# A change to a kernel

A Trainium2 kernel in raw Bass. Each change is traced through the code before it is run; then its result is given, and at the end why.

## The inputs

From the reference program:

~~~python
D_MODEL = 1024
BATCH = 1
SEQ = 256
DEPTH = 1
CTX_LEN = 256
GRID_W = 64
NORM_EPS = 1e-6
SGU_WIDTH = 1024
SGU_GROUPS = 8
SGU_GROUP_DIM = SGU_WIDTH // SGU_GROUPS
CHUNK = 128
TINY_DIM = 64
ATTN_BLOCK = 128
ROPE_BASE = 10000.0
NA_HEADS = 16
NA_HEAD_DIM = 32
NA_WIDTH = NA_HEADS * NA_HEAD_DIM
NA_ROWS = 8
NA_COLS = 16
N_EXPERTS = 64
TOP_K = 8
EXPERT_FF = 256
SHARED_FF = 256
ROUTE_SCALE = 2.5
EXPERT_BLOCK = 128
COL_U = 0
COL_V = COL_U + SGU_WIDTH
COL_TQ = COL_V + SGU_WIDTH
COL_TK = COL_TQ + TINY_DIM
COL_TV = COL_TK + TINY_DIM
COL_NQ = COL_TV + TINY_DIM
COL_NK = COL_NQ + NA_WIDTH
COL_NV = COL_NK + NA_WIDTH
COL_GA = COL_NV + NA_WIDTH
COL_GB = COL_GA + D_MODEL
IN_WIDTH = COL_GB + D_MODEL
DEPTH_2 = 2
HEAD_DIM = 64
SB_HEADS = 8
MOBA_HEADS = 8
SB_WIDTH = SB_HEADS * HEAD_DIM
MOBA_WIDTH = MOBA_HEADS * HEAD_DIM
SB_Q_BLOCK = 128
MOBA_BLOCK = 256
MOBA_TOPK = 3
MOBA_Q_CHUNK = 128
ROPE_THETA = 500000.0
ROPE_DIM = HEAD_DIM // 4
LN_EPS = 1e-5
def setup_inputs(seed=0):
    out = dict(first_inputs(seed))
    for name, value in second_inputs(seed + 1).items():
        if name != "x":
            out[name + "_2"] = value
    return out
def setup_inputs(seed=0):
    import zlib
    import numpy as np
    out = dict(_drawn_inputs(seed))
    spreads = {}
    factors = {'b_in': 4.1, 'sgu_ln_b': 8.0, 'na_rpb': 21.678}
    for name, (base, spread) in spreads.items():
        noise = np.random.default_rng([zlib.crc32(name.encode()), seed]).standard_normal(out[name].shape)
        drawn = base * np.exp(spread * noise) if base else spread * noise
        out[name] = __import__('jax').numpy.asarray(drawn.astype(out[name].dtype))
    for name, factor in factors.items():
        out[name] = (out[name] * factor).astype(out[name].dtype)
    return out
~~~

## The kernel

This version passes the check below. Parts that the changes do not touch are left out, as marked.

~~~python
from contextlib import ExitStack
import numpy as np
import concourse.bass as bass
from concourse import mybir
ALU = mybir.AluOpType
ACT = mybir.ActivationFunctionType
AX_X = mybir.AxisListType.X
F32 = mybir.dt.float32
U32 = mybir.dt.uint32
I32 = mybir.dt.int32
P = 128
D = 1024
S = 256
TT = S // P
KT = D // P
CTX = 256
GRID_W = 64
ROWS = S // GRID_W
NORM_EPS = 1e-6
LN_EPS = 1e-5
GROUPS = 8
TINY = 64
NH, NDH = 16, 32
NW = NH * NDH
NA_ROWS, NA_COLS = 8, 16
E = 64
TOP_K = 8
FF = 256
ROUTE_SCALE = 2.5
CAP = 80
XB = 4
ROUND = 3
COL_U, COL_V, COL_TQ = 0, D, 2 * D
COL_NQ = COL_TQ + 3 * TINY
COL_NK, COL_NV = COL_NQ + NW, COL_NQ + 2 * NW
COL_GA = COL_NQ + 3 * NW
COL_GB = COL_GA + D
L2 = 2
H2, DH2 = 8, 64
W2 = H2 * DH2
ROPE2 = DH2 // 4
DFF = 2816
FT = DFF // P
ALPHA = (2 * L2) ** 0.25
CHUNK = 512
MASKED = -1e30
SLOTS = 9
SLOT = 2048
ARENA = 30464
DR = 6
CONST = {}
_at = 0
for _name, _n in [("ident", P), ("ones", P), ("past01", P), ("future", P), ("own_future", P),
                  ("window", GRID_W), ("zeros", S), ("tcos", TT * 32), ("tsin", TT * 32),
                  ("pcos", TT * 8), ("psin", TT * 8), ("earlier", P), ("slot", CAP), ("expert", E), ("token", TT)]:
    CONST[_name] = (_at, _n)
    _at += _n
N_CONST = _at
def constants():
    c = np.zeros((P, N_CONST), np.float32)
    def put(name, value):
        at, n = CONST[name]
        c[:, at:at + n] = np.asarray(value, np.float32).reshape(P, n)
    q, k = np.arange(P)[:, None], np.arange(P)[None, :]
    put("ident", q == k)
    put("ones", np.ones((P, P)))
    put("past01", k < q)
    put("future", np.where(k <= q, 0.0, MASKED))
    put("own_future", np.where(k < q, 0.0, MASKED))
    cq, ck = (np.arange(P) % GRID_W)[:, None], np.arange(GRID_W)[None, :]
    start = np.clip(cq - NA_COLS // 2, 0, GRID_W - NA_COLS)
    put("window", np.where((ck >= start) & (ck < start + NA_COLS), 0.0, MASKED))
    put("earlier", q < k)
    put("slot", np.broadcast_to(np.arange(1, CAP + 1), (P, CAP)))
# ... lines 75 to 89 left out
    def __init__(self, slots):
        self.slots = list(slots)
        self.at = 0
        self.count = {s: 0 for s in self.slots}
        self.place = {}
        self.owner = {s: None for s in self.slots}
        self.before = {}
        self.in_loop = None
        self.iterations = {}
    def take(self, key):
        s = self.slots[self.at % len(self.slots)]
        assert key not in self.place, key
        self.place[key] = (s, self.count[s], 0)
        self.before[key] = [self.owner[s]] if self.owner[s] is not None else []
        self.owner[s] = key
        self.count[s] += 1
        self.at += 1
        if self.in_loop is not None:
            self.in_loop[1].append(key)
    def loop(self):
        self.in_loop = (self.at, [], dict(self.count), dict(self.owner))
# ... lines 111 to 123 left out
HEAD = [2 * j + side for side in range(P // DH2) for j in range(H2 * DH2 // P)]
ITEMS = [(t, h, CHUNK // (P * (t + 1)), P * (t + 1))
         for t in range(TT) for h in range(0, H2, CHUNK // (P * (t + 1)))]
NI = len(ITEMS)
LAST_OF_TILE = [max(i for i, it in enumerate(ITEMS) if it[0] == t) for t in range(TT)]
NA_STEPS = TT * NH
def plan():
    main, long, hold = Ring([0, 1, 2]), Ring([3, 4, 5, 6]), Ring([7])
    units = Ring(range(SLOTS))
    freed_by, sources, order = {}, {}, []
    def unit(key, job, *source):
        units.take(key)
        freed_by[key] = job
        sources[key] = source
        order.append(key)
    def chunk(key, job, *source):
        for half in range(2):
            unit(key + (half,), job, "rows", *source, half)
# ... lines 142 to 213 left out
    for t in range(TT):
        main.take(("rk", t))
    main.take(("cnt", 0))
    for i in range(2):
        hold.take(("ix", i))
# ... lines 219 to 226 left out
    def expert_step(which, down_which, turn):
        if which is not None:
            unit(("eg", which), ("gu", which), "expert", "w_e_gate")
            unit(("eu", which), ("gu", which), "expert", "w_e_up")
            main.take(("gu", which))
        if turn is not None:
            for half in range(2):
                main.take(("gT", turn, half))
        if down_which is not None:
            unit(("ed", down_which), ("yd", down_which, 1), "expert", "w_e_down")
            for n in range(2):
                long.take(("yd", down_which, n))
# ... lines 239 to 293 left out
        for t in range(TT):
            long.take(("fd", n, t))
    for pair in range(FT // 2 + 1):
        if pair < FT // 2:
            unit(("fg", pair), ("fg", 2 * pair + 1), "ff", "w_ffn_gate_2", pair * FF)
            unit(("fu", pair), ("fg", 2 * pair + 1), "ff", "w_ffn_up_2", pair * FF)
            for f in (2 * pair, 2 * pair + 1):
                main.take(("fg", f))
        if pair:
            d = pair - 1
            after = ("fg", 2 * (d + 2)) if d + 2 < FT // 2 else ("fd", 0, 0) if d + 2 == FT // 2 else ("fd", 1, 1)
            unit(("fd", d), after, "down", "w_ffn_down_2", d * FF)
    for r in (main, long, hold, units):
        r.end_loop(L2)
    banks = {**main.place, **long.place, **hold.place}
    return banks, units, freed_by, sources, order
FILL_NAMES = [("qm", 0), ("km", 0), ("vm", 0), ("gs", 0), ("gs", 1), ("gm", 0), ("gm", 1)]
FILLERS = [(name, n, t) for name, n in FILL_NAMES for t in range(TT)]
LAYER_KEYS = ("l_in", "bs", "bm", "l_wo", "fg", "fu", "fd")
DVE_STEPS_PER_LAYER = 104
def build(nc, a):
    banks, units, freed_by, sources, order = plan()
    ctx = ExitStack()
    with ctx:
        def sb(name, *dims, dt=F32):
            return ctx.enter_context(nc.sbuf_tensor(name, [P, *dims], dt))
        sems = {}
        def sem(name):
            if name not in sems:
                sems[name] = ctx.enter_context(nc.semaphore(name))
            return sems[name]
        psum = [ctx.enter_context(nc.psum_tensor(f"bank{b}", [P, CHUNK], F32)) for b in range(8)]
        bank_full = [sem(f"bank_full{b}") for b in range(8)]
        bank_free = [sem(f"bank_free{b}") for b in range(8)]
        landed = [sem(f"weights_landed{s}") for s in range(SLOTS)]
        ring = sb("weight_ring", SLOTS, SLOT)
        const = sb("const", N_CONST)
        x = sb("x", TT, D)
        cols = sb("cols", 440)
        arena = sb("arena", ARENA)
        token_of = sb("token_of", E + 1, dt=U32)
        token_now = sb("token_now", ROUND, dt=U32)
        row_of = sb("row_of", TT * TOP_K, dt=U32)
        top_e = sb("top_e", TT * TOP_K, dt=U32)
        counts = sb("counts", E + 1, dt=I32)
        def k(name, *dims):
            at, n = CONST[name]
            v = const[:, at:at + n]
            return v
        class Columns:
            def __init__(self):
                self.at = 0
            def take(self, n):
                self.at += n
                assert self.at <= 440
                return cols[:, self.at - n:self.at]
        cc = Columns()
        c_col = cc.take(2 * KT)
        sc_col = cc.take(2 * KT)
        ada_b = cc.take(48)
        mod = cc.take(96)
        gain = cc.take(2 * KT)
        mixA = cc.take(2 * KT)
        in_b = cc.take(8)
        bs = cc.take(GROUPS)
        small = cc.take(64)
        cols_na = cc.take(NA_STEPS), cc.take(NA_STEPS)
        mbn, mbs = cc.take(TT * H2), cc.take(TT * H2)
        w_of, pos_of, row_f = (cc.take(TT * TOP_K) for _ in range(3))
        lnm, lnv = cc.take(2 * TT), cc.take(2 * TT)
        def area(at, *dims):
            n = int(np.prod(dims))
            assert at + n <= ARENA
            v = arena[:, at:at + n]
            if len(dims) == 2:
                return v.rearrange("p (a b) -> p a b", b=dims[1])
            if len(dims) == 3:
                return v.rearrange("p (a b c) -> p a b c", b=dims[1], c=dims[2])
            return v
        posb = area(0, NH, DR, GRID_W)
        ga, gb, mg = area(0, TT, D), area(2048, TT, D), area(4096, TT, D)
        hT = area(6144, KT, 2 * S)
        oaT, mT = area(6144, KT, S), area(8192, KT, S)
        xn, cn = area(10240, TT, D), area(12288, TT, D)
        v_, u_ = xn, cn
        nqT, nkT, nv = area(14336, 4, S), area(15360, 4, 2 * S), area(17408, 4, NW)
        rows = area(14336, 4, D)
        pr, prT = area(19456, 2, CHUNK), area(20480, 2, CHUNK)
        junk = area(19456, 2048)
# ... lines 383 to 396 left out
        rt_b = area(7680, E)
        score, biased, rep_, wt = (area(7744 + 128 * i, TT, E) for i in range(4))
        top = area(8256, TT, 8)
        pos = area(8272, TT, E)
        over = area(8400, TT, E)
# ... lines 402 to 412 left out
        gates = area(10240, 2, TT, D)
        o = area(14336, 2, TT, W2)
        oT = area(16384, 2, 4 * S)
        lmg, lmT = area(18432, TT, D), area(20480, KT, S)
        ln = area(22528, 4, D)
        es, rw, wT_ = area(26624, 2, CHUNK), area(27648, 2, CHUNK), area(28672, 2, CHUNK)
        rope = area(29696, 4, 128)
        fh = area(2048, FT, S)
        silu = area(26624, 2, S)
        def bank(key):
            return psum[banks[key][0]]
        def wait_bank(eng, key, it=0):
            b, n, per = banks[key]
            if n or per:
                eng.wait_ge(bank_free[b], n + it * per)
        def wait_full(eng, key, it=0):
            b, n, per = banks[key]
            eng.wait_ge(bank_full[b], n + 1 + it * per)
        def wait_out(eng, key, it=0):
            b, n, per = banks[key]
            eng.wait_ge(bank_free[b], n + 1 + it * per)
        def full(ins, key):
            ins.then_inc(bank_full[banks[key][0]], 1)
        def out(ins, key):
            ins.then_inc(bank_free[banks[key][0]], 1)
        def wait_around(eng, first, key, it):
            wait_out(eng, first)
            b, n, per = banks[key]
            assert n + 1 > per
            eng.wait_ge(bank_free[b], n + 1 - per + it * per)
        def wait_weights(eng, key, it=0):
            s, n, per = units.place[key]
            eng.wait_ge(landed[s], 16 * (n + 1 + it * per))
        def w(key, rows_, cols_):
            s = units.place[key][0]
            return ring[:, s, 0:rows_ * cols_].rearrange("p (k n) -> p k n", n=cols_)
        pieces = [(COL_TQ, 3 * TINY, ("tiny", 3)), (COL_NV, CHUNK, ("nv", 3))]
        for name, col in (("v", COL_V), ("u", COL_U), ("ga", COL_GA), ("gb", COL_GB)):
            for n in range(2):
                pieces.append((col + n * CHUNK, CHUNK, (name, n, 1)))
        piece_of = {p[2][:-1]: i for i, p in enumerate(pieces)}
        def wait_piece(eng, i):
            eng.wait_ge(sem(f"bias_landed{i % 2}"), 16 * (i // 2 + 1))
        block = ctx.enter_context(nc.Block())
        def overflow(eng, body):
            eng.wait_ge(sem("counts_ready"), 1)
            most = eng.value_load(counts[0:1, E:E + 1], min_val=0, max_val=S)
            with eng.If(most > CAP):
                done = eng.alloc_register(f"over_done_{eng.engine.name}")
                eng.reg_mov(done, 0)
                with eng.Fori(0, E) as e:
                    n = eng.value_load(counts[0:1, bass.ds(e, 1)], min_val=0, max_val=S)
                    with eng.If(n > CAP):
                        body(e, eng.snap(done, min_val=0, max_val=E - 1))
                        eng.reg_add(done, done, 1)
        @block.sync
        def _(sp):
            def load(key, it=0):
                s = units.place[key][0]
                for before in units.before[key]:
                    back = before[0] == "previous iteration"
                    job = freed_by[before[1] if back else before]
                    at = (it - 1) if back else it
                    if not back and units.iterations.get(before) != units.iterations.get(key):
                        at = units.iterations.get(before, 1) - 1
                    b, n, per = banks[job]
                    if back:
                        assert n + 1 > per, (key, job)
                    sp.wait_ge(bank_full[b], n + 1 + at * per)
                    if not isinstance(at, int):
                        sp.sem_inc(sem("slots_freed"), 1)
                kind, *src = sources[key]
                if kind == "rows":
                    name, col, half = src
                    m = a[name][it] if name.endswith("_2") else a[name]
                    dst = w(key, 4, CHUNK)
                    view = m[half * CHUNK:(half + 1) * CHUNK, col:col + CHUNK]
                elif kind == "half":
                    name, col = src
                    m = a[name][it] if name.endswith("_2") else a[name]
                    dst, view = w(key, 4, CHUNK), m[:, col:col + CHUNK]
                elif kind == "tiny":
                    dst, view = w(key, KT, 3 * TINY), a["w_in"][:, COL_TQ:COL_NQ]
                elif kind == "ff":
                    name, col = src
                    m = a[name][it] if name.endswith("_2") else a[name]
                    dst, view = w(key, KT, FF), m[:, col:col + FF]
                elif kind == "down":
                    name, row = src
                    m = a[name][it] if name.endswith("_2") else a[name]
                    dst, view = w(key, 2, D), m[row:row + FF, :]
                else:
                    which = key[1]
                    e = it if it is not None else 0
                    if which == "last":
                        e = E - 1
                    elif which == "first":
                        e = 0
                    else:
                        e = it * ROUND + which + (0 if src[0] == "w_e_down" else 1)
                    view = a[src[0]][e].rearrange("(p k) n -> p k n", p=P)
                    dst = w(key, 2, D) if src[0] == "w_e_down" else w(key, KT, FF)
                    sp.dma_start(dst, view).then_inc(landed[s], 16)
                    return
                sp.dma_start(dst, view.rearrange("(k p) n -> p k n", p=P)).then_inc(landed[s], 16)
            def is_expert(key):
                return key[0] in ("eg", "eu", "ed")
            sp.dma_start(x[:, :, :], a["x"].rearrange("(t p) d -> p t d", p=P)).then_inc(sem("x_landed"), 16)
            sp.dma_start(cn, a["ctx"].rearrange("(t p) d -> p t d", p=P)).then_inc(sem("ctx_landed"), 16)
            for key in order:
                if key[0] not in LAYER_KEYS and (not is_expert(key) or key[1] == "first"):
                    load(key)
            with sp.Fori(0, (E - 1) // ROUND) as it:
                for key in order:
                    if is_expert(key) and key[1] in range(ROUND):
                        load(key, it)
            load(("ed", "last"))
            def loads(e, done):
                sp.wait_ge(sem("over_tensor"), 6 * done + 1)
                for j, (name, rows_, cols_) in enumerate((("w_e_gate", KT, FF), ("w_e_up", KT, FF), ("w_e_down", 2, D))):
                    sp.dma_start(ring[:, j, :].rearrange("p (k n) -> p k n", n=cols_),
                                 a[name][e].rearrange("(k p) n -> p k n", p=P)).then_inc(sem("over_landed"), 16)
            overflow(sp, loads)
            with sp.Fori(0, L2) as layer:
                for key in order:
                    if key[0] in LAYER_KEYS:
                        load(key, layer)
            sp.wait_ge(sem("x_new"), TT + 2 * TT * L2)
            sp.dma_start(a["out"].rearrange("(t p) d -> p t d", p=P), x[:, :, :]).then_inc(sem("stored"), 16)
            sp.wait_ge(sem("stored"), 16)
        @block.gpsimd
        def _(pool):
            def bcast(name, at, n):
                return bass.AP(tensor=a[name].tensor, offset=at, ap=[[0, P], [1, n]])
            s = sem("small_landed")
            pool.dma_start(c_col, a["c_cols"]).then_inc(s, 16)
            pool.dma_start(ada_b, a["b_ada_cols"]).then_inc(s, 16)
            pool.dma_start(gain, a["gains"]).then_inc(s, 16)
            pool.dma_start(in_b, a["b_in_cols"]).then_inc(s, 16)
            pool.dma_start(bs, a["b_s_cols"]).then_inc(s, 16)
            pool.dma_start(const[:, :], a["consts"]).then_inc(s, 16)
            for i, (col, n, _) in enumerate(pieces[:2]):
                pool.dma_start(bias[:, i, 0:n], bcast("b_in", col, n)).then_inc(sem(f"bias_landed{i}"), 16)
            width = 2 * NA_COLS - 1
            table = NH * (2 * NA_ROWS - 1) * width
            pool.dma_start(a["rpb_copies"], bass.AP(tensor=a["na_rpb"].tensor, offset=0, ap=[[0, GRID_W], [1, table]]))\
                .then_inc(sem("copies_stored"), 16)
            pool.wait_ge(sem("copies_stored"), 16)
            for half in range(2):
                first = NA_ROWS - 1 - (TT - 1) * 2 - half
                for r in range(DR):
                    pool.dma_start(
                        posb[half * GRID_W:(half + 1) * GRID_W, :, r, :],
                        bass.AP(tensor=a["rpb_copies"].tensor, offset=(first + r) * width + NA_COLS - 1,
                                ap=[[table - 1, GRID_W], [(2 * NA_ROWS - 1) * width, NH], [1, GRID_W]]),
                    ).then_inc(sem("posb_landed"), 16)
            pool.dma_start(ln_g, bcast("sgu_ln_g", 0, D)).then_inc(sem("sgu_landed"), 16)
            pool.dma_start(ln_b, bcast("sgu_ln_b", 0, D)).then_inc(sem("sgu_landed"), 16)
            pool.dma_start(wsT, a["w_sT"]).then_inc(sem("sgu_landed"), 16)
            pool.dma_start(w_tiny[0:TINY, :], a["tiny_w_o"]).then_inc(sem("sgu_landed"), 16)
            pool.wait_ge(s, 16 * 6)
            pool.wait_ge(sem("posb_landed"), 16 * 2 * DR)
            flat = posb.rearrange("p h r c -> p (h r) c")
            nc.gpsimd.tensor_tensor(flat, flat, k("window").unsqueeze(1).to_broadcast([P, NH * DR, GRID_W]),
                                    ALU.add).then_inc(sem("posb_ready"), 1)
            for i, (col, n, _) in enumerate(pieces):
                if i >= 2:
# ... lines 580 to 587 left out
            def gather(e, slot):
                nc.gpsimd.tensor_copy(token_now[0:CAP, slot:slot + 1], token_of[0:CAP, bass.ds(e, 1)])\
                    .then_inc(sem("token_now_ready"), 1)
                pool.wait_ge(sem("token_now_ready"), e + 1)
                pool.sem_inc(sem("gathers_begun"), 1)
                nc.gpsimd.indirect_dma_start(
                    out=xg[0:CAP, slot, :], out_offset=None, in_=a["h2_rows"],
                    in_offset=bass.IndirectOffsetOnAxis(ap=token_now[0:CAP, slot:slot + 1], axis=0),
                ).then_inc(sem(f"gathered{slot}"), 16)
            pool.wait_ge(sem("h2_stored"), 16)
# ... lines 598 to 612 left out
            for i in range(TT * TOP_K):
                if i >= 4:
                    pool.wait_ge(sem("row_added"), i - 3)
                nc.gpsimd.indirect_dma_start(
                    out=back[:, i % 4, :], out_offset=None, in_=a["expert_rows"].rearrange("e c d -> (e c) d"),
                    in_offset=bass.IndirectOffsetOnAxis(ap=row_of[:, i:i + 1], axis=0),
                ).then_inc(sem(f"returned{i % 4}"), 16)
            with pool.Fori(0, L2) as layer:
                pool.wait_ge(sem("x_new"), TT + 2 * TT * layer)
                for j, name in enumerate(("ln_mix_g_2", "ln_mix_b_2", "ln_ffn_g_2", "ln_ffn_b_2")):
                    row = a[name][layer]
                    pool.dma_start(ln[:, j, :], row.partition_broadcast(P)).then_inc(sem("ln_landed"), 16)
        def wait_weights_of_item(eng, i, it):
            if i < NI:
                eng.wait_ge(sem("stick_weights"), NI * it + i + 1)
            else:
                wait_out(eng, ("sc", i), it)
        @block.tensor
        def _(pe):
            mm = nc.tensor.matmul
            def turn(dst, src, m=P):
                return nc.tensor.transpose(dst, src, k("ident")[0:m, 0:m])
            def turns(key, pieces_, it=0):
                wait_bank(pe, key, it)
                for j, src in enumerate(pieces_):
                    last = turn(bank(key)[0:src.shape[1], j * P:(j + 1) * P], src)
                full(last, key)
            def turn_tiles(key, src, g, it=0):
                turns(key, [src[:, t, (2 * g + j) * P:(2 * g + j + 1) * P] for j in range(2) for t in range(TT)], it)
            def token_major(key, left, t, units_, kts, it=0, cols_=CHUNK, done=True):
                wait_bank(pe, key, it)
                n = 0
                for uk in units_:
                    wait_weights(pe, uk, it)
                    wv = w(uk, kts, cols_)
                    for j in range(kts):
                        last = mm(bank(key)[:, 0:cols_], left[:, n, t * P:(t + 1) * P], wv[:, j, :],
                                  start=(n == 0), stop=(n == kts * len(units_) - 1))
                        n += 1
                full(last, key)
            def feature_major(key, right, tokens, units_, fts, it=0):
                wait_bank(pe, key, it)
                for s_, f in enumerate(fts):
                    for n in range(KT):
                        uk = units_[n // 4]
                        if s_ == 0 and n % 4 == 0:
                            wait_weights(pe, uk, it)
                        last = mm(bank(key)[:, s_ * tokens:(s_ + 1) * tokens],
                                  w(uk, 4, CHUNK)[:, n % 4, f * P:(f + 1) * P], right[:, n, 0:tokens],
                                  start=(n == 0), stop=(n == KT - 1))
                full(last, key)
            def both(key):
                return [key + (0,), key + (1,)]
            def modulation(job, chunks):
                wait_bank(pe, job)
                for i, n in enumerate(chunks):
                    for u in both(("ada", n)):
                        wait_weights(pe, u)
                    for f in range(4):
                        for kt in range(KT):
                            at = 2 * (4 * i + f)
                            last = mm(bank(job)[:, at:at + 2], w(("ada", n, kt // 4), 4, CHUNK)[:, kt % 4, f * P:(f + 1) * P],
                                      sc_col[:, 2 * kt:2 * kt + 2], start=(kt == 0), stop=(kt == KT - 1))
                full(last, job)
# ... lines 677 to 804 left out
            def gate_up(key, right, gk, uk, f, f_in_unit, it=0):
                wait_bank(pe, key, it)
                for j, unit_key in enumerate((gk, uk)):
                    wait_weights(pe, unit_key, it)
                    for kt in range(KT):
                        last = mm(bank(key)[:, j * S:(j + 1) * S], w(unit_key, KT, FF)[:, kt, f_in_unit * P:(f_in_unit + 1) * P],
                                  right[:, kt, :], start=(kt == 0), stop=(kt == KT - 1))
                full(last, key)
            pe.wait_ge(sem("chosen"), TT)
            for t in range(TT):
# ... lines 815 to 818 left out
                full(last, ("rk", t))
            wait_bank(pe, ("cnt", 0))
            for t in range(TT):
                last = mm(bank(("cnt", 0))[:, 0:E], k("ones"), rep_[:, t, :], start=(t == 0), stop=(t == TT - 1))
            full(last, ("cnt", 0))
            for i, batches in enumerate((range(1), range(1, E // XB))):
                wait_bank(pe, ("ix", i))
# ... lines 826 to 849 left out
            def turn_rows(which, slot, it=0):
                for half in range(2):
                    key = ("gT", which, half)
                    wait_bank(pe, key, it)
                    for j in range(4):
                        src = xg[0:CAP, slot, :].rearrange("c (p k) -> c k p", k=KT)[:, 4 * half + j, :]
                        last = turn(bank(key)[:, j * CAP:(j + 1) * CAP], src, CAP)
                    full(last, key)
            def expert_hidden(which, slot, it=0):
                key = ("gu", which)
                wait_bank(pe, key, it)
                for j, u in enumerate(("eg", "eu")):
                    wait_weights(pe, (u, which), it)
                    wv = w((u, which), KT, FF).rearrange("p k (m f) -> p k f m", f=2)
                    for f in range(2):
                        at = (2 * j + f) * CAP
                        for kt in range(KT):
                            last = mm(bank(key)[:, at:at + CAP], wv[:, kt, f, :], xgT[:, slot, kt * CAP:(kt + 1) * CAP],
                                      start=(kt == 0), stop=(kt == KT - 1))
                full(last, key)
            def expert_down(which, slot, it=0):
                wait_weights(pe, ("ed", which), it)
                for n in range(2):
                    key = ("yd", which, n)
                    wait_bank(pe, key, it)
                    for f in range(2):
                        last = mm(bank(key)[0:CAP, :], hid[:, slot, f * CAP:(f + 1) * CAP],
                                  w(("ed", which), 2, D)[:, f, n * CHUNK:(n + 1) * CHUNK], start=(f == 0), stop=(f == 1))
                    full(last, key)
            pe.wait_ge(sem("gathered0"), 16)
            turn_rows("first", 0)
            for half in range(2):
                wait_out(pe, ("gT", "first", half))
            expert_hidden("first", 0)
            pe.wait_ge(sem("gathered1"), 16)
            turn_rows("second", 1)
            with pe.Fori(0, (E - 1) // ROUND) as it:
                for j in range(ROUND):
                    for half in range(2):
                        if j:
                            wait_out(pe, ("gT", j - 1, half), it)
                        else:
                            wait_around(pe, ("gT", "second", half), ("gT", ROUND - 1, half), it)
                    expert_hidden(j, (j + 1) % ROUND, it)
                    s_ = (j + 2) % ROUND
                    pe.wait_ge(sem(f"gathered{s_}"), 16 * (it + (2 if s_ < 2 else 1)))
                    turn_rows(j, s_, it)
                    if j:
                        wait_out(pe, ("gu", j - 1), it)
                    else:
                        wait_around(pe, ("gu", "first"), ("gu", ROUND - 1), it)
                    expert_down(j, j, it)
            wait_out(pe, ("gu", ROUND - 1), (E - 1) // ROUND - 1)
            expert_down("last", 0)
            def products(e, done):
                pe.wait_ge(sem("over_landed"), 48 * (done + 1))
                pe.wait_ge(sem("over_vector"), 6 * done + 1)
                for f in range(2):
                    for j in range(2):
                        wv = ring[:, j, :].rearrange("p (k n) -> p k n", n=FF)
                        for kt in range(KT):
                            last = mm(psum[f][:, j * S:(j + 1) * S], wv[:, kt, f * P:(f + 1) * P], h2T[:, kt, :],
                                      start=(kt == 0), stop=(kt == KT - 1))
                    last.then_inc(sem("over_tensor"), 1)
                pe.wait_ge(sem("over_vector"), 6 * done + 3)
                wv = ring[:, 2, :].rearrange("p (k n) -> p k n", n=D)
                for n in range(2):
                    for t in range(TT):
                        for f in range(2):
                            last = mm(psum[2 + 2 * n + t][:, :], ffs[:, f, t * P:(t + 1) * P],
                                      wv[:, f, n * CHUNK:(n + 1) * CHUNK], start=(f == 0), stop=(f == 1))
                        last.then_inc(sem("over_tensor"), 1)
            for n in range(2):
                wait_out(pe, ("yd", "last", n))
            pe.sem_inc(sem("over_tensor"), 1)
            overflow(pe, products)
            with pe.Fori(0, L2) as layer:
                pe.wait_ge(sem("x_new"), TT + 2 * TT * layer)
                for g in range(4):
                    turn_tiles(("l_xT", g), x, g, layer)
                for g in range(4):
                    wait_out(pe, ("l_xT", g), layer)
                for name in ("qs", "ks"):
                    for p in range(2):
                        feature_major((name, p), xT, S, both(("l_in", name)), (2 * p, 2 * p + 1), layer)
                for t in range(TT):
                    token_major(("vs", t), xT, t, both(("l_in", "vs")), 4, layer)
                for name in ("qs", "ks", "vs"):
                    for p in range(2):
                        wait_out(pe, (name, p), layer)
                for i in range(2 * NI + 2):
                    if i < 2 * NI:
                        b = i // NI
                        if i == NI:
                            for name in ("qmT", "kmT"):
                                for p in range(2):
                                    wait_out(pe, (name, p), layer)
                            for t in range(TT):
                                wait_out(pe, ("vm", 0, t), layer)
                        t, h0, nh, keys = ITEMS[i % NI]
# ... lines 950 to 1029 left out
        def _(act):
            A = nc.scalar.activation
# ... lines 1032 to 1101 left out
            def silus(job, it=0):
                for f in range(2):
                    wait_full(act, (job, f), it)
                    A(act_ff[:, f, :], bank((job, f))[:, 0:S], ACT.Silu).then_inc(sem("silu_done"), 1)
# ... lines 1106 to 1108 left out
            def rows_out(which, slot, it=0):
                wait_full(act, ("gT", which, 0), it)
                out(A(xgT[:, slot, 0:4 * CAP], bank(("gT", which, 0))[:, 0:4 * CAP], ACT.Copy), ("gT", which, 0))
            def silu_of(which, slot, it=0):
                wait_full(act, ("gu", which), it)
                A(sil[:, slot, :], bank(("gu", which))[:, 0:2 * CAP], ACT.Silu).then_inc(sem("sil_done"), 1)
            def output(which, slot, it, row):
                act.wait_ge(sem(f"rows_stored{slot}"), 16 * (it + 1))
                wait_full(act, ("yd", which, 0), it)
                out(A(ys[0:CAP, slot, 0:CHUNK], bank(("yd", which, 0))[0:CAP, :], ACT.Copy), ("yd", which, 0))
                for n in range(2):
                    wait_out(act, ("yd", which, n), it)
                act.dma_start(a["expert_rows"][row], ys[0:CAP, slot, :]).then_inc(sem(f"rows_stored{slot}"), 16)
            for s_ in range(ROUND):
                act.sem_inc(sem(f"rows_stored{s_}"), 16)
            rows_out("first", 0)
            silu_of("first", 0)
# ... lines 1126 to 1131 left out
            output("last", 0, (E - 1) // ROUND, E - 1)
            def silus_over(e, done):
                for f in range(2):
                    act.wait_ge(sem("over_tensor"), 6 * done + 2 + f)
                    A(act_ff[:, f, :], psum[f][:, 0:S], ACT.Silu).then_inc(sem("over_scalar"), 1)
            overflow(act, silus_over)
            act.wait_ge(sem("sums3"), 1)
            A(small[:, 34:36], small[:, 32:34], ACT.Sqrt).then_inc(sem("roots3"), 1)
# ... lines 1140 to 1204 left out
        def _(dve):
            V = nc.vector
            own = sem("vector_step")
            count = [0, 0, 0]
            def step(ins, it=0):
                ins.then_inc(own, 1)
                count[0] += 1
                return ins
            def settle(it=None):
                dve.wait_ge(own, count[0] if it is None else count[0] + it * count[2])
            def rms(src, at, slot):
                for t in range(TT):
                    step(V.tensor_tensor_reduce(junk[:, 0:D], src[:, t, :], src[:, t, :], 1.0 / D, NORM_EPS,
                                                ALU.mult, ALU.add, small[:, at + t:at + t + 1]))
                    settle()
# ... lines 1220 to 1235 left out
            def add_bias(key, f0, nf):
                out(V.tensor_tensor(m3[:, f0:f0 + nf, :], bank(key)[:, 0:2 * nf].rearrange("p (f w) -> p f w", w=2),
                                    ada_b[:, f0:f0 + nf].unsqueeze(2).to_broadcast([P, nf, 2]), ALU.add), key)
                wait_out(dve, key)
# ... lines 1240 to 1254 left out
            def biased_out(key, dst, n=CHUNK, lo=0):
                wait_full(dve, key)
                i = piece_of[key[:-1]]
                wait_piece(dve, i)
                out(V.tensor_tensor(dst, bank(key)[:, lo:n], bias[:, i % 2, lo:n], ALU.add), key)
# ... lines 1260 to 1275 left out
                def table(name):
                    tab = k(name)[:, t * 32:(t + 1) * 32].rearrange("p (a f) -> p a f", f=16)
                    return tab
# ... lines 1279 to 1301 left out
            def na_out(t):
                dve.wait_ge(sem("na_summed"), NH * (t + 1))
                step(V.reciprocal(cols_na[1][:, t * NH:(t + 1) * NH], cols_na[1][:, t * NH:(t + 1) * NH]))
                settle()
                out(V.tensor_tensor(ob[:, t, :].rearrange("p (h d) -> p h d", d=NDH),
                                    bank(("nO", t))[:, :].rearrange("p (h d) -> p h d", d=NDH),
                                    cols_na[1][:, t * NH:(t + 1) * NH].unsqueeze(2).to_broadcast([P, NH, NDH]),
                                    ALU.mult), ("nO", t))
# ... lines 1310 to 1411 left out
                    wait_out(dve, ("wo", n, t))
                    step(V.tensor_tensor(x[:, t, c], x[:, t, c], ga[:, t, c], ALU.add))
            settle()
            for t in range(TT):
                last = V.tensor_tensor_reduce(junk[:, 0:D], x[:, t, :], x[:, t, :], 1.0 / D, NORM_EPS,
                                              ALU.mult, ALU.add, small[:, 24 + t:25 + t])
                if t == 0:
                    step(last)
                    settle()
            last.then_inc(sem("sums2"), 1)
            dve.wait_ge(sem("roots2"), 1)
            step(V.reciprocal(small[:, 26:28], small[:, 26:28]))
            settle()
            for t in range(TT):
                step(V.scalar_tensor_tensor(out=h2[:, t, :], in0=x[:, t, :], scalar=small[:, 26 + t:27 + t],
                                            in1=rows[:, 2, :], op0=ALU.mult, op1=ALU.mult))
                settle()
                V.tensor_tensor(h2[:, t, :], h2[:, t, :], rows[:, 3, :], ALU.add).then_inc(sem("h2_ready"), 1)
            dve.wait_ge(sem("router_landed"), 32)
            for t in range(TT):
                wait_out(dve, ("rt", t))
                step(V.tensor_tensor(biased[:, t, :], score[:, t, :], rt_b, ALU.add))
                settle()
                step(V.max(top[:, t, :], biased[:, t, :]))
                settle()
                step(V.match_replace(rep_[:, t, :], top[:, t, :], biased[:, t, :], MASKED))
                settle()
                step(V.tensor_tensor(rep_[:, t, :], rep_[:, t, :], biased[:, t, :], ALU.not_equal))
                settle()
                step(V.tensor_tensor_reduce(wt[:, t, :], rep_[:, t, :], score[:, t, :], 1.0, 0.0, ALU.mult, ALU.add,
                                            small[:, 28 + t:29 + t]))
                settle()
                step(V.reciprocal(small[:, 30 + t:31 + t], small[:, 28 + t:29 + t]))
                settle()
                step(V.tensor_scalar(wt[:, t, :], wt[:, t, :], small[:, 30 + t:31 + t], ROUTE_SCALE, ALU.mult, ALU.mult))
                V.max_index(top_e[:, t * TOP_K:(t + 1) * TOP_K], top[:, t, :], biased[:, t, :]).then_inc(sem("chosen"), 1)
            dve.wait_ge(sem("chosen"), TT)
            for t in range(TT):
                wait_full(dve, ("rk", t))
                out(V.scalar_tensor_tensor(out=pos[:, t, :], in0=bank(("rk", t))[:, 0:E], scalar=1.0, in1=rep_[:, t, :],
                                           op0=ALU.add, op1=ALU.mult), ("rk", t))
            wait_full(dve, ("cnt", 0))
            step(V.tensor_reduce(small[:, 36:37], bank(("cnt", 0))[:, 0:E], AX_X, ALU.max))
            out(V.tensor_copy(counts[:, 0:E], bank(("cnt", 0))[:, 0:E]), ("cnt", 0))
            step(V.memset(token_of[:, :], 0))
            settle()
            V.tensor_copy(counts[:, E:E + 1], small[:, 36:37]).then_inc(sem("counts_ready"), 1)
            for t in range(TT):
                wait_out(dve, ("rk", t))
            def onehots(b):
                for t in range(TT):
                    if b >= ROUND and b - ROUND >= 1:
                        dve.wait_ge(sem("onehot_used"), b - ROUND)
                    elif b == ROUND:
                        dve.wait_ge(sem("slots_found"), 1)
                    V.tensor_tensor(onehot[:, b % ROUND, t * XB * CAP:(t + 1) * XB * CAP].rearrange("p (e c) -> p e c", e=XB),
                                    k("slot").unsqueeze(1).to_broadcast([P, XB, CAP]),
                                    pos[:, t, XB * b:XB * (b + 1)].unsqueeze(2).to_broadcast([P, XB, CAP]),
                                    ALU.is_equal).then_inc(sem("onehot_ready"), 1)
            onehots(0)
            dve.wait_ge(sem("slots_found"), 1)
            out(V.tensor_copy(token_of[0:CAP, 0:XB], bank(("ix", 0))[0:CAP, 0:XB]), ("ix", 0))
            for b in range(1, E // XB):
                onehots(b)
            dve.wait_ge(sem("slots_found"), 2)
            out(V.tensor_copy(token_of[0:CAP, XB:E], bank(("ix", 1))[0:CAP, XB:E]), ("ix", 1))
            for f in range(2):
                dve.wait_ge(sem("silu_done"), f + 1)
                out(V.tensor_tensor(ffs[:, f, :], act_ff[:, f, :], bank(("shg", f))[:, S:2 * S], ALU.mult), ("shg", f))
            for t in range(TT):
                at = t * TOP_K
                step(V.tensor_copy(row_f[:, at:at + TOP_K], top_e[:, at:at + TOP_K]))
                step(V.tensor_scalar(over[:, t, :], pos[:, t, :], float(CAP), None, ALU.is_gt))
            settle()
            for t in range(TT):
                step(V.tensor_tensor(over[:, t, :], over[:, t, :], wt[:, t, :], ALU.mult))
                for j in range(TOP_K):
                    at = t * TOP_K + j
                    for src, dst in ((pos, pos_of), (wt, w_of)):
                        step(V.scalar_tensor_tensor(out=biased[:, t, :],
                                                    in0=k("expert"), scalar=row_f[:, at:at + 1], in1=src[:, t, :],
                                                    op0=ALU.is_equal, op1=ALU.mult, accum_out=dst[:, at:at + 1]))
                        settle()
            step(V.scalar_tensor_tensor(out=row_f, in0=row_f, scalar=float(CAP), in1=pos_of, op0=ALU.mult, op1=ALU.add))
            step(V.tensor_scalar(pos_of, pos_of, float(CAP), None, ALU.is_le))
            settle()
            step(V.tensor_tensor(w_of, w_of, pos_of, ALU.mult))
            step(V.scalar_tensor_tensor(out=row_f, in0=row_f, scalar=-1.0, in1=pos_of, op0=ALU.add, op1=ALU.mult))
            settle()
            V.tensor_copy(row_of[:, :], row_f).then_inc(sem("row_of_ready"), 1)
            for n in range(2):
                for t in range(TT):
                    wait_full(dve, ("shd", n, t))
                    out(V.tensor_copy(y[:, t, n * CHUNK:(n + 1) * CHUNK], bank(("shd", n, t))[:, :]), ("shd", n, t))
            for n in range(2):
                for t in range(TT):
                    wait_out(dve, ("shd", n, t))
            def rows_out(which, slot, it=0):
                wait_full(dve, ("gT", which, 1), it)
                out(V.tensor_copy(xgT[:, slot, 4 * CAP:], bank(("gT", which, 1))[:, 0:4 * CAP]), ("gT", which, 1))
            def hidden(which, slot, e, it=0):
                dve.wait_ge(sem("sil_done"), e + 1)
                out(V.tensor_tensor(hid[:, slot, :], sil[:, slot, :], bank(("gu", which))[:, 2 * CAP:4 * CAP], ALU.mult),
                    ("gu", which))
            def output(which, slot, it=0):
                dve.wait_ge(sem(f"rows_stored{slot}"), 16 * (it + 1))
                wait_full(dve, ("yd", which, 1), it)
                out(V.tensor_copy(ys[0:CAP, slot, CHUNK:], bank(("yd", which, 1))[0:CAP, :]), ("yd", which, 1))
            rows_out("first", 0)
            hidden("first", 0, 0)
            rows_out("second", 1)
            with dve.Fori(0, (E - 1) // ROUND) as it:
                for j in range(ROUND):
                    hidden(j, (j + 1) % ROUND, it * ROUND + j + 1, it)
                    rows_out(j, (j + 2) % ROUND, it)
                    output(j, j, it)
            output("last", 0, (E - 1) // ROUND)
            dve.sem_inc(sem("over_vector"), 1)
            def sums(e, done):
                for f in range(2):
                    dve.wait_ge(sem("over_scalar"), 2 * done + f + 1)
                    V.tensor_tensor(ffs[:, f, :], act_ff[:, f, :], psum[f][:, S:2 * S], ALU.mult)\
                        .then_inc(sem("over_vector"), 1)
                for n in range(2):
                    for t in range(TT):
                        c = slice(n * CHUNK, (n + 1) * CHUNK)
                        dve.wait_ge(sem("over_tensor"), 6 * done + 4 + 2 * n + t)
                        V.scalar_tensor_tensor(out=y[:, t, c], in0=psum[2 + 2 * n + t][:, :], scalar=over[:, t, bass.ds(e, 1)],
                                               in1=y[:, t, c], op0=ALU.mult, op1=ALU.add).then_inc(sem("over_vector"), 1)
                dve.wait_ge(sem("over_vector"), 6 * done + 7)
            overflow(dve, sums)
            for i in range(TT * TOP_K):
                t = i // TOP_K
                dve.wait_ge(sem(f"returned{i % 4}"), 16 * (i // 4 + 1))
                if i % TOP_K:
                    dve.wait_ge(sem("row_added"), i)
                V.scalar_tensor_tensor(out=y[:, t, :], in0=back[:, i % 4, :], scalar=w_of[:, i:i + 1], in1=y[:, t, :],
                                       op0=ALU.mult, op1=ALU.add).then_inc(sem("row_added"), 1)
            dve.wait_ge(sem("row_added"), TT * TOP_K)
            for t in range(TT):
                step(V.tensor_tensor(y[:, t, :], y[:, t, :], rows[:, 1, :], ALU.mult))
                settle()
                step(V.tensor_tensor(x[:, t, :], x[:, t, :], y[:, t, :], ALU.add))
                settle()
            for t in range(TT):
                last = V.tensor_tensor_reduce(junk[:, 0:D], x[:, t, :], x[:, t, :], 1.0 / D, NORM_EPS,
                                              ALU.mult, ALU.add, small[:, 32 + t:33 + t])
                if t == 0:
                    step(last)
                    settle()
            last.then_inc(sem("sums3"), 1)
            dve.wait_ge(sem("roots3"), 1)
            step(V.reciprocal(small[:, 34:36], small[:, 34:36]))
            settle()
            dve.wait_ge(sem("fin_landed"), 16)
            for t in range(TT):
                V.scalar_tensor_tensor(out=x[:, t, :], in0=x[:, t, :], scalar=small[:, 34 + t:35 + t],
                                       in1=fin_g, op0=ALU.mult, op1=ALU.mult).then_inc(sem("x_new"), 1)
            dve.wait_ge(sem("x_new"), TT)
            before = count[0]
            count[2] = DVE_STEPS_PER_LAYER
            with dve.Fori(0, L2) as layer:
                def layer_norm(jobs, g, b, which):
                    for n in range(2):
                        for t in range(TT):
                            c = slice(n * CHUNK, (n + 1) * CHUNK)
                            wait_full(dve, (jobs, n, t), layer)
                            out(V.scalar_tensor_tensor(out=x[:, t, c], in0=x[:, t, c], scalar=ALPHA,
                                                       in1=bank((jobs, n, t))[:, :], op0=ALU.mult, op1=ALU.add), (jobs, n, t))
                    for n in range(2):
                        for t in range(TT):
                            wait_out(dve, (jobs, n, t), layer)
                    for t in range(TT):
                        for n in range(2):
                            step(V.bn_stats(small[:, 40 + 6 * n:46 + 6 * n], x[:, t, n * CHUNK:(n + 1) * CHUNK]))
                        settle(layer)
                        dve.sem_inc(sem("stats_read"), 1)
                        step(V.bn_aggr(lnm[:, 2 * t:2 * t + 2], small[:, 40:52]))
                        settle(layer)
# ... lines 1591 to 1617 left out
                    def table(name):
                        return k(name)[:, t * half:(t + 1) * half].unsqueeze(1).to_broadcast([P, H2, half])
# ... lines 1620 to 1644 left out
                def heads_of(ap, nh):
                    return ap.rearrange("p (h k) -> p h k", h=nh)
                def stick_b(i):
# ... lines 1648 to 1658 left out
                    for j in range(nh):
                        back = slice((j + 1) * keys - 1, j * keys - 1 if j else None, -1)
                        step(V.tensor_tensor_scan(r_[:, back], e_[:, back], k("zeros")[:, 0:keys], 0.0, ALU.add, ALU.add))
                    settle(layer)
                    out(V.tensor_tensor(r_, z, r_, ALU.subtract), ("sc", i))
# ... lines 1664 to 1667 left out
                def block_max(i):
                    t, h0, nh, keys = ITEMS[i]
                    key = ("sc", NI + i)
                    wait_full(dve, key, layer)
                    diag = heads_of(bank(key)[:, :], nh)[:, :, keys - P:keys]
                    step(V.tensor_tensor(diag, diag, k("future").unsqueeze(1).to_broadcast([P, nh, P]), ALU.add))
                    settle(layer)
                    hh = t * H2 + h0
                    step(V.tensor_reduce(mbn[:, hh:hh + nh], heads_of(bank(key)[:, :], nh), AX_X, ALU.max))
                    settle(layer)
                    V.tensor_scalar(mbn[:, hh:hh + nh], mbn[:, hh:hh + nh], -1.0, None, ALU.mult).then_inc(sem("mb_max"), 1)
# ... lines 1679 to 1727 left out
def kernel(**inputs):
    import concourse.bacc as bacc
    from concourse.bass_utils import run_bass_kernel_spmd
    def arr(name):
        return np.asarray(inputs[name])
    def columns(v):
        return v.reshape(-1, P).T
# ... lines 1735 to 1756 left out
    for name, value in data.items():
        value = np.ascontiguousarray(value)
        arrays["in_" + name] = value
        handles[name] = nc.dram_tensor("in_" + name, value.shape, mybir.dt.from_np(value.dtype), kind="ExternalInput").ap()
    handles["out"] = nc.dram_tensor("out_0", (S, D), F32, kind="ExternalOutput").ap()
    handles["rpb_copies"] = nc.dram_tensor("rpb_copies", (GRID_W, data["na_rpb"].size), F32, kind="Internal").ap()
    handles["h2_rows"] = nc.dram_tensor("h2_rows", (S, D), F32, kind="Internal").ap()
    handles["expert_rows"] = nc.dram_tensor("expert_rows", (E, CAP, D), F32, kind="Internal").ap()
# ... lines 1765 to 1768 left out
~~~

## The check

Each version is built for the chip and then run in the instruction-level simulator with its race detector on. The run must end, and the outputs must be finite and agree with the reference within bounds. A version can fail by a data race, a semaphore race, a deadlock, NaN or inf, wrong values, a read of memory that it has not written, or a refusal by the build. The simulator fills memory that was never written with NaN and refuses most reads of bytes that still belong to an earlier tile.

## Change 1, to the kernel above

~~~diff
--- before.py
+++ after.py
@@ -27,7 +27,7 @@
 TOP_K = 8
 FF = 256
 ROUTE_SCALE = 2.5
-CAP = 80
+CAP = 65
 XB = 4
 ROUND = 3
 COL_U, COL_V, COL_TQ = 0, D, 2 * D
@@ -529,9 +529,13 @@
             load(("ed", "last"))
             def loads(e, done):
                 sp.wait_ge(sem("over_tensor"), 6 * done + 1)
+                sp.sem_inc(sem("slots_freed"), 1)
+                sp.wait_ge(sem("over_landed"), 48 * done + 16)
+                sp.sem_inc(sem("slots_freed"), 1)
                 for j, (name, rows_, cols_) in enumerate((("w_e_gate", KT, FF), ("w_e_up", KT, FF), ("w_e_down", 2, D))):
                     sp.dma_start(ring[:, j, :].rearrange("p (k n) -> p k n", n=cols_),
                                  a[name][e].rearrange("(k p) n -> p k n", p=P)).then_inc(sem("over_landed"), 16)
+            sp.sem_inc(sem("over_landed"), 16)
             overflow(sp, loads)
             with sp.Fori(0, L2) as layer:
                 for key in order:
@@ -902,7 +906,7 @@
             wait_out(pe, ("gu", ROUND - 1), (E - 1) // ROUND - 1)
             expert_down("last", 0)
             def products(e, done):
-                pe.wait_ge(sem("over_landed"), 48 * (done + 1))
+                pe.wait_ge(sem("over_landed"), 48 * done + 64)
                 pe.wait_ge(sem("over_vector"), 6 * done + 1)
                 for f in range(2):
                     for j in range(2):
~~~

### Trace

1. Hunks in order.
   - `CAP = 65`: resizes const `slot`, the `onehot`, `xgT`, `hid`, `sil` slices, partitions `0:CAP` of `xg`, `ys`, `token_of`, DRAM `expert_rows`, and the threshold `most > CAP`.
   - `loads`: adds a wait on `over_landed` and two increments of `slots_freed`.
   - Before `overflow(sp, loads)`: `sp.sem_inc(sem("over_landed"), 16)`.
   - `products`: the wait becomes `48 * done + 64`.

2. Shapes at 65. `("gu", which)` uses columns up to 4*65 = 260 of 512. `("gT", ...)` also uses 260. Both stay in one 2 KiB bank. A start such as column 65 is byte 260, a multiple of 4, so fp32 is legal. `xgT` spans 8*65 = 520 columns; ScalarE writes 0:260 and VectorE writes `4 * CAP:`, that is 260 onward. The products read `kt * CAP:(kt + 1) * CAP`, all of it written. The `onehots` write covers 4*65 = 260 columns per tile. Every printed slice scales with the name and shrinks.

3. Does 65 rows leave anything unwritten? `token_of` is cleared by `V.memset(token_of[:, :], 0)` and its columns `0:E` are then copied from the `ix` banks; an empty slot matches no one-hot, so its sum there is 0 and it gathers row 0. `ys[0:CAP]` is filled by both halves of `yd` and stored whole. Returned rows use `row_f * CAP + pos - 1`, multiplied by `pos_of` (`is_le` CAP). A token at position 66 gets row 0 and weight 0. The last valid row is 63*65+64 = 4159, below 4160. Const `slot` is built from `np.arange(1, CAP + 1)`. These accesses close.

4. Two tensor outputs cover 65 partitions: `bank(key)[0:CAP, :]` in `expert_down` and, read back, `ix`. The start partition is 0, and the readers take only `[0:CAP, ...]`. Groups use `start` on the first matmul and follow one another, so clearing bits over three quadrants disturbs no open group in the printed lines.

5. Counting `over_landed`. SP first adds 16. At done=0 it waits for 16, then three DMAs bring 64; PE waits 64. At done=1 SP waits 48+16 = 64, then reaches 112; PE waits 48+64 = 112. At done=2 the values are 112 and 160. Each PE wait needs all three full increments, and no later DMA is issued until the earlier 48 have arrived. With no overflow the semaphore stays at 16 and has no waiter.

6. Can the added wait deadlock? The 16 comes from SP itself, ahead of the conditional. `over_tensor` is 1 from `pe.sem_inc`, 7 after one expert (two plus four increments), and SP waits 1, then 7. This matches. `slots_freed` is incremented by SP in `load`, and no printed line waits on it.

7. The overflow handshake beyond the DMA: PE waits `over_vector` 1, makes two banks, ScalarE waits 2 and 3, VectorE multiplies to 3, PE waits 3, makes four banks, VectorE waits 4 to 7. The next expert begins at `over_vector` 7. These counts agree at done=0 and done=1.

8. What follows overflow on SP? The loop `for key in order: if key[0] in LAYER_KEYS: load(key, layer)` refills all nine slots, including 0, 1 and 2. Its waits are `sp.wait_ge(bank_full[b], ...)` on the ring's recorded previous owners. Overflow products increment only `over_tensor`, and nothing in `load` waits for that or for the last `over_landed`. After the last overflowing expert, a layer DMA may write slots 0 to 2 while the overflow weights land or are read. The Trainium skill's page "DMA: Bandwidth & Descriptors" says two DMAs are unordered unless the first's completion is waited for. If any expert holds more than 65 tokens, this is a data race.

9. Is that branch entered? `most` is the maximum of the counts. The mean is 256*8/64 = 32. The same unordered refill existed at CAP 80, so the passing version most plausibly had no count above 80. Whether the maximum lies in 66..80 depends on the data and cannot be computed from the printed lines. An exact cap of 65, rather than 64, is consistent with a cap fitted to the largest count. The added protection in the branch would also fit a branch that really runs. This remains open.

10. Weighing. The ordinary path at 65 is sound in shape, coverage and indexing, and the new semaphore arithmetic is consistent. The one fault is conditional: the layer refill of slots 0 to 2 after an overflow, which would be met as a data race. Without overflow, the riskiest access is the `expert_rows` gather, closed by the `is_le` mask and the row bound of 4159. The forecast leans to a pass, with a data race as the main alternative.

Verdict before the run: it passes the check (chance of passing: 63 in 100).

### Result

The version failed with a data race.

~~~text
RaceCondition: Single-core race (core 0)
WRITE(weight_ring) without proper synchronization with prior op WRITE(weight_ring) that updates over_landed to 32, but this WRITE only waited on over_landed >= 16. Both are SDMA packets (numbered per (queue, engine) ring, over the whole run, in the order their producers registered them): prior is packets on HWDGE queue of SP (qSPDynamicHW) engines 0,1,2,3,4,5,6,7,8,9,10,11,12,13,14,15 (#254 on engine 0); current is packets on HWDGE queue of SP (qSPDynamicHW) engines 0,1,2,3,4,5,6,7,8,9,10,11,12,13,14,15 (#257 on engine 0): same ring (engine 0), but no packet from #254 up to (not including) #25 [cut]
Prior Instruction I-308 :  SP DMACopy out=[dt.float32@weight_ring_set:[[18432, 128], [256, 8], [1, 256]], R64[SP_bcreg0_lo:SP_bcreg0_hi]] in=[dt.float32@in_w_e_gate_set:R[SP_tmp_306][[256, 128], [32768, 8], [1, 256]], R64[SP_bcreg0_lo:SP_bcreg0_hi]] queue=qSPDynamicHW mode=Copy oob_is_err=True cce_op=AluOpType.bypass single_packet=False ant_dge_precooked=True  update:S[over_landed]+=16
Current Instruction I-336 :  SP DMACopy out=[dt.float32@weight_ring_set:[[18432, 128], [512, 4], [1, 512]], R64[SP_bcreg0_lo:SP_bcreg0_hi]] in=[dt.float32@in_w_in_2_set:R[SP_tmp_334][[5120, 128], [655360, 4], [1, 512]], R64[SP_bcreg0_lo:SP_bcreg0_hi]] queue=qSPDynamicHW mode=Copy oob_is_err=True cce_op=AluOpType.bypass single_packet=False ant_dge_precooked=True  update:S[weights_landed0]+=16
~~~

## Trying a fix

Step 8 found this: I-308 is the `w_e_gate` DMA into slot 0 that brings `over_landed` from 16 to 32; I-336 is the `w_in_2` layer refill of slot 0. SP holds only `over_landed` >= 16. The message is cut.

~~~diff
--- before.py
+++ after.py
@@ -536,4 +536,5 @@
                     sp.dma_start(ring[:, j, :].rearrange("p (k n) -> p k n", n=cols_),
                                  a[name][e].rearrange("(k p) n -> p k n", p=P)).then_inc(sem("over_landed"), 16)
+                sp.wait_ge(sem("over_tensor"), 6 * done + 7)
             sp.sem_inc(sem("over_landed"), 16)
             overflow(sp, loads)
~~~

PE adds six to `over_tensor` per expert, after waiting for all three DMAs, so 7 at `done` 0 and 13 at `done` 1 put their writes and PE's reads before any refill. PE, ScalarE and VectorE need nothing further from SP to get there, so no deadlock follows. The overflow branch now runs to its end, and left-out area overlaps could show a hidden race; that is the main risk. Chance of passing: 80 in 100.

The patched version passed the check.

The pass confirms that the wait on `over_tensor` at the end of `loads` orders the layer refill behind the last overflow weights, though the patched version was not run on a chip. The patch cures the fault and keeps every line of the change. Between overflowing experts it only moves an existing count forward; after the last one it also holds refills of slots 3 to 8. The hidden race that the forecast feared from left-out areas was a guess, and none was reported.

## Why change 1 failed

The rule that decides the case is in the Trainium skill's page "DMA: Bandwidth & Descriptors": a later DMA on the same queue is not ordered behind an earlier one's write without a completion wait. The waits at the head of `loads` give that order only to the next overflowing expert, and likely there was just one on this input. At `CAP = 80` the same refill was unguarded; what protected it was likely that `most > CAP` was never true. A chip could be harmed, with mixed weights in the slot.

The trace in hindsight. Step 8 reached the reported pair; steps 9 and 10 misweighed it. Step 9 says the cap of 65 is "consistent with a cap fitted to the largest count". No printed line supports that, and the mean of 32 with nothing above 80 (likely, not printed) does not bound the maximum at 65. The same step named the range 66 to 80 that the lower threshold opens, and the opposite sign, the protection that the diff adds inside the branch, and it rightly left the question open. Step 10 then let the guess outweigh a fault that is there once one expert exceeds 65. The exact maximum cannot be read from the page, but the pass should not have been favoured.

The counts in steps 5 to 7 hold, and the patched version passed with them in place. Step 5's "no later DMA is issued" is true only of the next overflow DMAs, as step 8 itself shows.

To carry over. When a change can open a rarely taken branch that borrows part of a shared buffer, check the first writer after the branch. A wait at the head of each trip protects only the previous trip, so the last one needs its own wait for landing and reads, unless the waits of that writer already cover them.
